# A change to a kernel

A Trainium2 kernel in raw Bass. Each change is traced through the code before it is run; then its result is given, and at the end why.

## The inputs

From the reference program:

~~~python
D_MODEL = 4096
BATCH = 1
SEQ = 256
DEPTH = 1
HEAD_DIM = 128
W_A = D_MODEL // 4
W_B = D_MODEL // 2
W_C = D_MODEL - W_A - W_B
D_MIX = W_A + W_B + W_C
H_A = W_A // HEAD_DIM
DQK_A = HEAD_DIM // 2
DV_A = HEAD_DIM
GATE_CAP = 15.0
H_B = W_B // HEAD_DIM
HKV_B = 4
Q_LORA = 896
IDX_H = 16
IDX_D = 64
TOPK = 256
QBLK = 128
H_C = W_C // HEAD_DIM
DK_C = HEAD_DIM
DV_C = HEAD_DIM
CONV_K = 4
CHUNK = 64
EPS = 1e-6
IN_SPLITS = (H_A * DQK_A, H_A * DQK_A, W_A, H_A, H_A, W_A, W_A,
             Q_LORA, HKV_B * HEAD_DIM, HKV_B * HEAD_DIM, IDX_D, IDX_H, W_B,
             3 * W_C, H_C, H_C, W_C)
N_IN = sum(IN_SPLITS)
kernel_name = "hymba_style_mlstm_dsa_gdn_hybrid"
_drawn_inputs = setup_inputs
def setup_inputs(seed: int = 0) -> dict:
    key = jax.random.key(seed)
    ks = jax.random.split(key, 18)
    f32 = jnp.float32
    L = DEPTH
    def nrm(k, shape, scale):
        return scale * jax.random.normal(k, shape, f32)
    x = jax.random.normal(ks[0], (BATCH, SEQ, D_MODEL), f32)
    norm_g = 1.0 + nrm(ks[1], (L, D_MODEL), 0.02)
    w_in = nrm(ks[2], (L, D_MODEL, N_IN), D_MODEL ** -0.5)
    w_out = nrm(ks[3], (L, D_MIX, D_MODEL), D_MIX ** -0.5)
    m_ib = nrm(ks[4], (L, H_A), 0.1)
    m_fb = 3.0 + nrm(ks[5], (L, H_A), 0.5)
    m_norm_g = 1.0 + nrm(ks[6], (L, W_A), 0.02)
    a_cq_g = 1.0 + nrm(ks[7], (L, Q_LORA), 0.02)
    a_wuq = nrm(ks[8], (L, Q_LORA, W_B), Q_LORA ** -0.5)
    a_wuqi = nrm(ks[9], (L, Q_LORA, IDX_H * IDX_D), Q_LORA ** -0.5)
    a_qn_g = 1.0 + nrm(ks[10], (L, HEAD_DIM), 0.02)
    a_kn_g = 1.0 + nrm(ks[11], (L, HEAD_DIM), 0.02)
    a_ki_g = 1.0 + nrm(ks[12], (L, IDX_D), 0.02)
    a_ki_b = nrm(ks[13], (L, IDX_D), 0.02)
    d_conv_w = nrm(ks[14], (L, CONV_K, 3 * W_C), CONV_K ** -0.5)
    d_a_log = jnp.log(jax.random.uniform(ks[15], (L, H_C), f32, 1.0, 16.0))
    dt = jnp.exp(jax.random.uniform(ks[16], (L, H_C), f32, math.log(1e-3), math.log(1e-1)))
    d_dt_bias = dt + jnp.log(-jnp.expm1(-dt))
    d_norm_g = 1.0 + nrm(ks[17], (L, DV_C), 0.02)
    return {"x": x, "norm_g": norm_g, "w_in": w_in, "w_out": w_out,
            "m_ib": m_ib, "m_fb": m_fb, "m_norm_g": m_norm_g,
            "a_cq_g": a_cq_g, "a_wuq": a_wuq, "a_wuqi": a_wuqi, "a_qn_g": a_qn_g,
            "a_kn_g": a_kn_g, "a_ki_g": a_ki_g, "a_ki_b": a_ki_b,
            "d_conv_w": d_conv_w, "d_a_log": d_a_log, "d_dt_bias": d_dt_bias, "d_norm_g": d_norm_g}
def setup_inputs(seed=0):
    import zlib
    import numpy as np
    out = dict(_drawn_inputs(seed))
    spreads = {}
    factors = {'norm_g': 3.459,
     'm_ib': 8.0,
     'm_norm_g': 8.0,
     'a_cq_g': 7.461,
     'a_qn_g': 8.0,
     'a_kn_g': 8.0,
     'a_ki_g': 7.654,
     'a_ki_b': 8.0,
     'd_norm_g': 8.0}
    for name, (base, spread) in spreads.items():
        noise = np.random.default_rng([zlib.crc32(name.encode()), seed]).standard_normal(out[name].shape)
        drawn = base * np.exp(spread * noise) if base else spread * noise
        out[name] = jnp.asarray(drawn.astype(out[name].dtype))
    for name, factor in factors.items():
        out[name] = (out[name] * factor).astype(out[name].dtype)
    return out
~~~

## The kernel

This version passes the check below. Parts that the changes do not touch are left out, as marked.

~~~python
from contextlib import ExitStack
import concourse.bass as bass
from concourse import mybir
F32 = mybir.dt.float32
F32R = mybir.dt.float32r
BF16 = mybir.dt.bfloat16
ALU = mybir.AluOpType
ACT = mybir.ActivationFunctionType
AX_X = mybir.AxisListType.X
P = 128
D = 4096
SEQ = 256
M = SEQ // P
KT = D // P
HEAD = 128
W_A, W_B, W_C = D // 4, D // 2, D // 4
H_A, H_B, H_C = W_A // HEAD, W_B // HEAD, W_C // HEAD
# ... lines 18 to 28 left out
BIG = 3.3e38
C_AQ = 0
C_AK = C_AQ + H_A * DQK
C_AV = C_AK + H_A * DQK
C_AI = C_AV + W_A
C_AO = C_AI + 2 * H_A
C_AZ = C_AO + W_A
C_BCQ = C_AZ + W_A
C_BK = C_BCQ + Q_LORA
C_BV = C_BK + HKV * HEAD
C_BKI = C_BV + HKV * HEAD
C_BZ = C_BKI + IDX_D + IDX_H
C_CQKV = C_BZ + W_B
C_CB = C_CQKV + 3 * W_C
C_CZ = C_CB + 2 * H_C
N_IN = C_CZ + W_C
G_AI, G_AF, G_CB, G_CA, G_KI, G_WI, G_W = 0, 8, 16, 24, 32, 96, 112
R_NORM, R_CQ, R_QN, R_KN, R_KIG, R_KIB, R_MN, R_DN, R_N = 0, 32, 39, 40, 41, 42, 43, 51, 52
N_TAP = CONV_K * 3 * W_C // P
CH = 3 * W_C // P
RAW_BUFS = 4
SPLIT_BUFS = 4
AHEAD = SPLIT_BUFS - 1
X_AHEAD = 2
NX = KT // 2
X_PARTS = [(0, SEQ), (SEQ, 512)] + [(q, q + 512) for q in range(512, D, 512)]
RSQRT = 1597463007.0
NEWTON = 3
LEVELS = 7
UNITS = [(hg, m) for hg in range(H_C // 4) for m in range(M)]
USES = {"par": 2, "gt": 2, "gb": 1, "kx": 1, "conv": 1, "cn": 1, "ca": 2, "cg": 2, "ct": 1, "cm": 1, "cu": 1, "cv": 1,
        "ck": 1, "cs": 1, "cr": 1, "co": 2, "bt": 1, "bkt": 2, "bit": 2, "bsc": 2, "bqt": 2, "bs": 1, "bp": 1,
        "bo": 1, "at": 2, "ae": 2, "ap": 1, "yt": 1}
def plan():
    wide = 2
    blocks = []
    def block(kind, arg, operand, kts, per, width, matrix, col):
        blocks.append(dict(kind=kind, arg=arg, operand=operand, kts=kts, per=per, width=width, matrix=matrix,
                           col=col))
    full = list(range(KT))
    def project(kind, arg, col, width=512):
        block(kind, arg, "h", full, wide, width, "w_in", col)
    for j in range(6):
        project("conv", j, C_CQKV + 512 * j)
    project("gates", 512, C_BCQ + 512, Q_LORA - 512 + G_W)
    for j in range(2):
        project("silu", W_A + W_B + 512 * j, C_CZ + 512 * j)
    project("cq", 0, C_BCQ)
    project("bkv", 0, C_BK)
    project("bkv", 512, C_BV)
    for j in range(4):
        project("silu", W_A + 512 * j, C_BZ + 512 * j)
    for j in range(2):
        block("bi", j, "cq", list(range(QKT)), wide, 512, "wuqi", 512 * j)
    for j in range(4):
        project(("ao", "az")[j // 2], 512 * (j % 2), (C_AO, C_AZ)[j // 2] + 512 * (j % 2))
        block("bq", j, "cq", list(range(QKT)), wide, 512, "wuq", 512 * j)
    project("aqk", 0, C_AQ)
    project("aqk", 1, C_AK)
    project("av", 0, C_AV)
    project("av", 1, C_AV + 512)
    kt_a = W_A // P
    for n in range(D // 512):
        block("out1", n, "y", full[kt_a:], wide, 512, "w_out", 512 * n)
    for n in range(D // 512):
        block("out2", n, "y", full[:kt_a], wide, 512, "w_out", 512 * n)
    chunks, last = [], []
    for b, blk in enumerate(blocks):
        for i in range(0, len(blk["kts"]), blk["per"]):
            chunks.append((b, blk["kts"][i:i + blk["per"]]))
        last.append(len(chunks) - 1)
    woven = [[] for _ in chunks]
    def end(kind, arg=0):
        return next(last[b] for b, x in enumerate(blocks) if x["kind"] == kind and x["arg"] == arg)
    def weave(at, pieces, every=1):
        for piece in pieces:
            woven[at] += [] if piece is None else piece if isinstance(piece, list) else [piece]
            at += every
        return at
    for b, x in enumerate(blocks):
# ... lines 109 to 117 stand in the diff
    for u, (hg, m) in enumerate(UNITS):
# ... lines 119 to 146 stand in the diff
        for i, (name, arg) in enumerate(slot):
            slot[i] = (name, arg, use)
            order[name] = order.get(name, 0) + 1
            use += USES.get(name, 0)
    return blocks, chunks, last, woven, use
def hybrid_kernel(nc, x, norm_g, w_in, w_out, m_ib, m_fb, m_norm_g, a_cq_g, a_wuq, a_wuqi, a_qn_g, a_kn_g,
                  a_ki_g, a_ki_b, d_conv_w, d_a_log, d_dt_bias, d_norm_g, out):
    blocks, chunks, last, woven, _ = plan()
    U0 = NX + 1
    matrix = {
        "w_in": w_in[0].rearrange("(kt p) n -> p kt n", p=P),
        "w_out": w_out[0].rearrange("(kt p) n -> p kt n", p=P),
        "wuq": a_wuq[0].rearrange("(kt p) n -> p kt n", p=P),
        "wuqi": a_wuqi[0].rearrange("(kt p) n -> p kt n", p=P),
    }
    x_dram = x[0].rearrange("(m p) d -> p m d", p=P)
    out_dram = out[0].rearrange("(m p) d -> p m d", p=P)
    with ExitStack() as ctx:
        def sb(name, shape, dt=F32, stack=ctx):
            return stack.enter_context(nc.sbuf_tensor(name, shape, dt))
        def sem(name):
            return ctx.enter_context(nc.semaphore(name))
        def region(names):
            with ExitStack() as stack:
                return [sb(n, s, d, stack) for n, s, d in names]
        acc = [[ctx.enter_context(nc.psum_tensor(f"acc{b}{m}", [P, 512], F32)) for m in range(M)] for b in range(2)]
        mix = [ctx.enter_context(nc.psum_tensor(f"mix{b}", [P, 512], F32)) for b in range(4)]
        op_hi = sb("op_hi", [P, KT, SEQ], F32R)
        op_lo = sb("op_lo", [P, KT, SEQ], F32R)
        w_raw = sb("w_raw", [P, RAW_BUFS, 1024])
        w_hi = sb("w_hi", [P, SPLIT_BUFS, 1024], F32R)
        w_lo = sb("w_lo", [P, SPLIT_BUFS, 1024], F32R)
        _, csq_hi, _, csq_lo = region([("y_0", [P, W_A + 1024], F32), ("csq_hi", [P, 2, 512], F32R),
                                       ("y_1", [P, D - 1024], F32), ("csq_lo", [P, 2, 512], F32R)])
        y = sb("y", [P, M, D])
        kv = sb("kv", [P, M, 1024])
        ident = sb("ident", [P, P])
        ones = sb("ones", [P, P], F32R)
        sel = sb("sel", [8, 8, P], F32R)
        level = sb("level", [P, LEVELS, P], BF16)
        tri = sb("tri", [P, 2, P], BF16)
        cap = sb("cap", [P, P], BF16)
        low = sb("low", [P, P], BF16)
        par = sb("par", [P, R_N + N_TAP])
        small = sb("small", [P, M, G_W])
        rows_r, = region([("rows_r", [8, 6, SEQ], F32R)])
        rows = sb("rows", [8, 6, SEQ])
        gcol = sb("gcol", [P, 9, 8])
        gder = sb("gder", [P, 6, 8])
        hcol = sb("hcol", [8, 8])
        eps = sb("eps", [P, 1])
        ssq = sb("ssq", [P, M, NX // M])
        rstd = sb("rstd", [P, M])
        newton = sb("newton", [P, 8])
        newton2 = sb("newton2", [P, 8])
        newton_act = sb("newton_act", [P, 1])
        st = sb("st", [P, 48])
        kiT = sb("kiT", [P, SEQ])
        xs, norm_in = region([("xs", [P, M, D], F32), ("norm_in", [P, P], F32)])
        _, par_in, tap_in = region([("xs_", [P, M, D + P], F32), ("par_in", [P, P], F32), ("tap_in", [P, P], F32)])
        cT, c_kb, c_gam, c_at, c_bt, c_u, c_v, c_kd = region(
            [("cT", [P, CH, SEQ], F32)] + [(n, [P, 4, P], F32) for n in
             ("c_kb", "c_gam", "c_at", "c_bt", "c_u", "c_v", "c_kd")])
        c_s = c_kd
        kdup = kv[:, 1, 512:512 + SEQ].rearrange("p (m d) -> p m d", m=M)
        cq_hi, cq_lo, qs, b_sq, b_qT, b_kT, sc, b_s, b_p, b_pT, top8 = region(
            [("cq_hi", [P, QKT, SEQ], F32R), ("cq_lo", [P, QKT, SEQ], F32R), ("qs", [P, M, 512], F32),
             ("b_sq", [P, 1024], F32), ("b_qT", [P, 4, SEQ], F32), ("b_kT", [P, HKV, SEQ], F32),
             ("sc", [P, 3 * P], F32), ("b_s", [P, 512], F32), ("b_p", [P, 512], F32),
             ("b_pT", [P, 4, P], F32), ("top8", [P, 8], F32)])
        a_s, a_qT, a_kT, a_v, a_m, a_p, a_h, a_sq, acc0 = region(
            [("a_s", [P, M, 512], F32), ("a_qT", [P, 4, SEQ], F32), ("a_kT", [P, 4, SEQ], F32),
             ("a_v", [P, M, H_A, HEAD + 1], F32), ("a_m", [P, 3 * P], F32), ("a_p", [P, 3 * P], F32),
             ("a_h", [P, M, P], F32), ("a_sq", [P, P], F32), ("acc0", [P, M, W_A], F32)])
        par_in_ready = sem("par_in_ready")
        norm_in_ready = sem("norm_in_ready")
        x_ready = [sem(f"x_ready{q}") for q in range(len(X_PARTS))]
        raw_ready = [sem(f"raw_ready{b}") for b in range(RAW_BUFS)]
        const_ready = sem("const_ready")
        pool_step = sem("pool_step")
# ... lines 227 to 277 left out
        def raw_dmas(c):
# ... lines 279 to 283 left out
            if blk["kind"] == "gates":
                g0 = blk["width"] - G_W
                return [(dst[:, :, g:g + w], src[:, :, col:col + w]) for g, col, w in
                        ((0, blk["col"], g0), (g0 + G_AI, C_AI, 2 * H_A), (g0 + G_CB, C_CB, 2 * H_C),
# ... lines 288 to 328 left out
        def _(sp):
# ... lines 330 to 341 left out
            for c in range(1, NX - 2):
# ... lines 343 to 355 left out
            for c in range(NX - 2, len(chunks)):
# ... lines 357 to 364 left out
        def _(pool):
# ... lines 366 to 397 left out
            wait_read(pool, "bo", (HKV - 1, 2))
            for n in range(D // 512):
                if 512 * n == W_A:
                    for i in range(12, 16):
                        wait_read(pool, "yt", i)
# ... lines 403 to 408 left out
        def _(pe):
# ... lines 410 to 413 left out
            def chunk(c):
# ... lines 415 to 427 left out
                for i, kt, ms in order:
# ... lines 429 to 431 left out
                    if blk["operand"] == "cq":
                        wait_read(pe, "bt", kt // 2)
                    if blk["kind"] in ("out1", "out2") and blk["arg"] == 0:
                        wait_read(pe, "yt", kt // 2)
# ... lines 436 to 473 left out
            def conv(i, use):
                wait_stored(pe, "conv", i // 2)
# ... lines 476 to 481 left out
            def cn(i, use):
# ... lines 483 to 535 left out
            def cv(u, use):
# ... lines 537 to 541 left out
            def ck(u, use):
# ... lines 543 to 547 left out
            def cs(u, use):
                hg, m = UNITS[u]
                wait_read(pe, "co", u - 1, 1)
                heads4(use, lambda a: cT[:, 8 + 4 * hg + a, m * P:m * P + P], lambda a: c_s[:, a, :])
            def cr(u, use):
                wait_read(pe, "cu", (u, LEVELS - 1))
                wait_read(pe, "cv" if UNITS[u][1] == 0 else "cs", u)
                heads4(use, lambda a: c_u[:, a, :], lambda a: c_v[:, a, :])
            def co(u, use):
                hg, m = UNITS[u]
                wait_read(pe, "cr", u)
                heads4(use, lambda a: c_bt[:, a, :], lambda a: c_v[:, a, :])
                if m == 0:
                    wait_read(pe, "ck", u)
# ... lines 562 to 564 left out
            def bt(i, use):
# ... lines 566 to 582 left out
            def bkt(_, use):
                pe.wait_ge(bk_norm, 2)
                turn8(use, kv[:, :, 0:512])
            def bit(j, use):
                wait_stored(pe, "bi", j)
                turn8(use, qs)
            def bsc(arg, use):
                j, p = arg
                wait_read(pe, "kx", 0)
                wait_read(pe, "bit", j, p // 2)
# ... lines 593 to 602 left out
            def bs(arg, use):
                g, v = arg
                for i in range(2):
                    wait_read(pe, "bkt", 0, i)
# ... lines 607 to 616 left out
            def bp(arg, use):
                g, v = arg
                pe.wait_ge(b_exp, 3 * g + v + 1)
                wait_emptied(pe, use)
                for i in range(4):
                    ins = turn(bank(use)[:, i * P:i * P + P], b_p[:, i * P:i * P + P])
                end_fill(ins, use)
            def bo(arg, use):
                g, v = arg
                wait_read(pe, "bp", arg)
                wait_emptied(pe, use)
                for i in range(4):
                    val = kv[:, 0 if v == 0 else i % 2, 512 + g * P:512 + g * P + P]
                    o = i if v == 0 else i // 2
                    ins = nc.tensor.matmul(bank(use)[:, o * P:o * P + P], b_pT[:, i, :], val,
                                           start=(v == 0 or i % 2 == 0), stop=(v == 0 or i % 2 == 1))
                end_fill(ins, use)
            def at(j, use):
                wait_stored(pe, "aqk", j)
                turn8(use, a_s)
            def ae(h, use):
                half = slice(64 * (h % 2), 64 * (h % 2) + 64)
                for i in range(2):
                    wait_read(pe, "at", 0, i)
                    wait_read(pe, "at", 1, i)
                for i in range(2):
                    wait_emptied(pe, use + i)
                    b = bank(use + i)
                    if i == 0:
                        ins = spread(b[:, 0:SEQ], h, rows_r[:, 0, :], rows_r[:, 1, :])
                    else:
                        nc.tensor.matmul(b[:, 0:SEQ], a_kT[half, h // 2, 0:P], a_qT[half, h // 2, :], start=True,
                                         stop=True)
                        ins = nc.tensor.matmul(b[:, SEQ:3 * P], a_kT[half, h // 2, P:SEQ],
                                               a_qT[half, h // 2, P:SEQ], start=True, stop=True)
                    end_fill(ins, use + i)
            def ap(h, use):
                wait_read(pe, "ae", h, 1)
                pe.wait_ge(a_one, 1)
                wait_stored(pe, "av", 1)
                wait_emptied(pe, use)
                w = HEAD + 1
                b = bank(use)
                nc.tensor.matmul(b[:, 0:w], a_p[:, 0:P], a_v[:, 0, h, :], start=True, stop=True)
                nc.tensor.matmul(b[:, 256:256 + w], a_p[:, P:2 * P], a_v[:, 0, h, :], start=True, stop=False)
                end_fill(nc.tensor.matmul(b[:, 256:256 + w], a_p[:, 2 * P:3 * P], a_v[:, 1, h, :], start=False,
                                          stop=True), use)
            def yt(i, use):
                if i < 4:
                    pe.wait_ge(a_y, H_A)
                elif i < 12:
                    wait_read(pe, "bo", (HKV - 1, 2))
                else:
                    pe.wait_ge(c_y, len(UNITS))
                wait_emptied(pe, use)
                for j in range(2):
                    for m in range(M):
                        ins = turn(bank(use)[:, j * SEQ + m * P:j * SEQ + m * P + P],
                                   y[:, m, (2 * i + j) * P:(2 * i + j) * P + P])
                end_fill(ins, use)
            def par_columns(_, use):
                pe.wait_ge(par_in_ready, PAR_DMAS)
                wait_emptied(pe, use)
                end_fill(turn(bank(use)[:, 0:R_N - R_CQ], par_in[0:R_N - R_CQ, :], R_N - R_CQ), use)
                wait_emptied(pe, use + 1)
                end_fill(turn(bank(use + 1)[:, 0:N_TAP], tap_in[0:N_TAP, :], N_TAP), use + 1)
            pieces = dict(par=par_columns, gt=gt, gb=gb, kx=kx, conv=conv, cn=cn, ca=ca, cg=cg, ct=ct, cm=cm, cu=cu, cv=cv, ck=ck,
                          cs=cs, cr=cr, co=co, bt=bt, bkt=bkt, bit=bit, bsc=bsc, bqt=bqt, bs=bs, bp=bp, bo=bo,
                          at=at, ae=ae, ap=ap, yt=yt)
            def x_columns(i):
                use = 1 + i
                pe.wait_ge(x_ready[i if i < 2 else i // 2 + 1], 16)
                wait_emptied(pe, use)
                for j in range(2):
                    for m in range(M):
                        ins = turn(bank(use)[:, j * SEQ + m * P:j * SEQ + m * P + P],
                                   xs[:, m, (2 * i + j) * P:(2 * i + j) * P + P])
                end_fill(ins, use)
            pe.wait_ge(const_ready, 1)
            pe.wait_ge(norm_in_ready, 16)
            end_fill(turn(bank(0)[:, 0:R_CQ], norm_in[0:R_CQ, :], R_CQ), 0)
            for i in range(X_AHEAD):
# ... lines 699 to 706 stand in the diff
                    if name in pieces:
                        pieces[name](arg, U0 + use)
        @block.scalar
        def _(act):
            steps = [0]
            func = nc.scalar.activation
            def step(ins):
                steps[0] += 1
                ins.then_inc(act_step, 1)
                act.wait_ge(act_step, steps[0])
            def done_bank(ins, use):
                ins.then_inc(emptied[use % 4], 1)
            def split_hi(c):
                act.wait_ge(raw_ready[c % RAW_BUFS], raw_count(c))
                if c >= SPLIT_BUFS:
                    d = c - SPLIT_BUFS
                    b = chunks[d][0]
                    if d == last[b]:
                        act.wait_ge(acc_ready, b + 1)
                    else:
                        act.wait_ge(split_used, d + 1 - b)
                n = len(chunks[c][1]) * blocks[chunks[c][0]]["width"]
                func(split_ap(w_hi, c), w_raw[:, c % RAW_BUFS, 0:n], ACT.Copy).then_inc(hi_ready, 1)
            def evac(b, _):
                blk = blocks[b]
                kind, arg, w = blk["kind"], blk["arg"], blk["width"]
                if kind in ("out1", "out2"):
                    return
                act.wait_ge(rstd_ready, 1)
                act.wait_ge(acc_ready, b + 1)
                if kind in ("silu", "ao", "az"):
                    for m in range(M):
                        dst = acc[b % 2][m][:] if kind == "az" else y[:, m, arg:arg + 512]
                        ins = func(dst, acc[b % 2][m][:], ACT.Sigmoid if kind == "ao" else ACT.Silu,
                                   scale=rstd[:, m:m + 1])
                        if m == 0:
                            step(ins)
                    ins.then_inc(az_ready if kind == "az" else acc_read[b % 2], 1)
                    return
                for m in range(M):
                    src = acc[b % 2][m][:, 0:w]
                    if kind == "gates":
                        func(small[:, m, :], src[:, w - G_W:w], ACT.Copy, scale=rstd[:, m:m + 1])
                        dst, src = y[:, m, arg:arg + w - G_W], src[:, 0:w - G_W]
                    elif kind == "conv":
                        dst = conv_stage(arg)[:, m, :]
                    elif kind == "cq":
                        dst = y[:, m, 0:w]
                    elif kind == "bkv":
                        dst = kv[:, m, arg:arg + w]
                    elif kind in ("bi", "bq"):
                        dst = qs[:, m, :]
                    elif kind == "aqk":
                        dst = a_s[:, m, :]
                    else:
                        dst = a_v[:, m, 4 * arg:4 * arg + 4, 0:HEAD]
                        src = src.rearrange("p (h d) -> p h d", h=4)
                    if kind in ("bi", "bq"):
                        ins = func(dst, src, ACT.Copy)
                    else:
                        ins = func(dst, src, ACT.Copy, scale=rstd[:, m:m + 1])
                    if m == 0:
                        step(ins)
                ins.then_inc(acc_read[b % 2], 1)
            def gt(_, use):
                wait_filled(act, use)
                act.wait_ge(head_ready, 1)
                b = bank(use)
                func(rows[:, 0, :], b[0:8, 0:SEQ], ACT.Tanh, bias=hcol[:, 4:5], scale=1 / GATE_CAP).then_inc(g_act, 1)
                done_bank(func(rows[:, 1, :], b[0:8, SEQ:2 * SEQ], ACT.Tanh, bias=hcol[:, 5:6],
                               scale=1 / GATE_CAP), use)
                act.wait_ge(emptied[use % 4], use // 4 + 1)
                func(rows[:, 1, :], rows[:, 1, :], ACT.Exp, scale=-GATE_CAP)
                wait_filled(act, use + 1)
                b = bank(use + 1)
                func(rows[:, 3, :], b[0:8, 0:SEQ], ACT.Exp, scale=-1.0).then_inc(g_act, 1)
                ins = func(rows[:, 2, :], b[0:8, SEQ:2 * SEQ], ACT.Identity, bias=hcol[:, 3:4])
                done_bank(ins, use + 1)
                act.wait_ge(emptied[(use + 1) % 4], (use + 1) // 4 + 1)
                func(rows[:, 1, :], rows[:, 1, :], ACT.Ln, bias=1.0).then_inc(g_act, 1)
# ... lines 787 to 803 left out
            def conv(i, use):
# ... lines 805 to 811 left out
                wait_read(act, "conv", i)
                t = cT[:, 2 * i:2 * i + 2, :].rearrange("p c t -> p (c t)")
                func(t, t, ACT.Silu).then_inc(conv_ready, 1)
            def csq(i, use):
# ... lines 816 to 819 left out
                if i >= 2:
                    wait_filled(act, use_of["cn", i - 2])
                func(csq_hi[:, i % 2, :], c_square(i), ACT.Copy).then_inc(c_sq, 1)
            def cn(i, use):
                wait_filled(act, use)
                done_bank(func(c_norm(i), bank(use)[:], ACT.Ln, bias=eps[:]), use)
            def ce(i, use):
                wait_read(act, "cn", i)
# ... lines 828 to 840 left out
            def cv(u, use):
# ... lines 842 to 847 left out
            def ck(u, use):
# ... lines 849 to 854 left out
            def cr(u, use):
                wait_filled(act, use)
                done_bank(func(c_v[:].rearrange("p a b -> p (a b)"), bank(use)[:], ACT.Copy), use)
            def co(u, use):
# ... lines 859 to 868 left out
                wait_read(act, "co", u)
                func(c_gam[:].rearrange("p a b -> p (a b)"), c_at[:].rearrange("p a b -> p (a b)"),
                     ACT.Square).then_inc(c_osq, 1)
            def bn(_, use):
# ... lines 873 to 879 left out
            def bt(i, use):
# ... lines 881 to 890 left out
            def bkn(_, use):
# ... lines 892 to 897 left out
            def bkt(_, use):
# ... lines 899 to 902 left out
            def bit(j, use):
# ... lines 904 to 907 left out
            def bsc(arg, use):
# ... lines 909 to 921 left out
            def bs(arg, use):
# ... lines 923 to 929 left out
            def bp(arg, use):
                wait_filled(act, use)
                done_bank(func(b_pT[:].rearrange("p a b -> p (a b)"), bank(use)[:], ACT.Copy), use)
            def at(j, use):
# ... lines 934 to 938 left out
            def ae(h, use):
                wait_read(act, "ae", h)
# ... lines 941 to 949 left out
            def yt(i, use):
# ... lines 951 to 957 left out
            pieces = dict(evac=evac, gt=gt, g2=g2, g4=g4, gb=gb, gs=gs, conv=conv, csq=csq, cn=cn, ce=ce, ca=ca, ct=ct, cv=cv,
                          ck=ck, cr=cr, co=co, bn=bn, bt=bt, bkn=bkn, bqn=bqn, bkt=bkt, bit=bit, bsc=bsc, bqt=bqt,
                          bs=bs, bp=bp, at=at, ae=ae, ap=ap, yt=yt)
# ... lines 961 to 977 left out
            for c in range(AHEAD):
                if c < X_AHEAD:
                    x_hi(c)
                split_hi(c)
            for c in range(len(chunks)):
                if c + AHEAD < len(chunks):
                    split_hi(c + AHEAD)
                if c + X_AHEAD < NX:
                    x_hi(c + X_AHEAD)
                if c < NX - 1:
                    x_square(c)
                    if c == NX - 2:
# ... lines 990 to 998 left out
        def _(dve):
# ... lines 1000 to 1121 left out
            def conv(i, use):
# ... lines 1123 to 1132 left out
            def csq(i, use):
# ... lines 1134 to 1182 left out
            def cs(u, use):
                hg, m = UNITS[u]
                wait_filled(dve, use)
                wait_read(dve, "cv", u)
# ... lines 1187 to 1191 left out
            def co(u, use):
# ... lines 1193 to 1195 left out
                wait_read(dve, "co", u, 1)
# ... lines 1197 to 1202 left out
            def cy(u, use):
# ... lines 1204 to 1210 left out
            def bn(_, use):
# ... lines 1212 to 1216 left out
            def bt(i, use):
# ... lines 1218 to 1236 left out
            def bkn(_, use):
# ... lines 1238 to 1240 left out
            def bsc(arg, use):
                j, p = arg
                for s in range(2):
                    h = 8 * j + 2 * p + s
                    wait_read(dve, "bsc", arg, s)
# ... lines 1246 to 1290 left out
            def bs(arg, use):
# ... lines 1292 to 1302 left out
            def bo(arg, use):
# ... lines 1304 to 1312 left out
            def at(j, use):
                if j == 0:
                    vec.memset(a_v[:, :, :, HEAD:HEAD + 1], 1.0).then_inc(a_one, 1)
            def ae(h, use):
# ... lines 1317 to 1334 left out
            def ay(h, use):
# ... lines 1336 to 1344 left out
            def yt(i, use):
# ... lines 1346 to 1360 left out
            pieces = dict(par=par_columns, evac=evac, g1=g1, g3=g3, gb=gb, gs=gs, kn=kn, kr=kr, kd=kd, kx=kx, conv=conv, csq=csq, ce=ce, ca=ca, cg=cg, cm=cm, cu=cu, cs=cs,
                          co=co, cy=cy, bn=bn, bt=bt, bkn=bkn, bqn=bqn, bsc=bsc, btk=btk, bts=bts, bs=bs, bo=bo, at=at, ae=ae, ap=ap, ay=ay,
                          yt=yt)
# ... lines 1364 to 1375 left out
            for c in range(AHEAD):
                if c < X_AHEAD:
                    x_lo(c)
                split_lo(c)
            for c in range(len(chunks)):
                if c + AHEAD < len(chunks):
                    split_lo(c + AHEAD)
                if c + X_AHEAD < NX:
                    x_lo(c + X_AHEAD)
                if c == NX - 1:
                    dve.wait_ge(ss_ready, NX)
# ... lines 1387 to 1412 left out
~~~

## The check

Each version is built for the chip and then run in the instruction-level simulator with its race detector on. The run must end, and the outputs must be finite and agree with the reference within bounds. A version can fail by a data race, a semaphore race, a deadlock, NaN or inf, wrong values, a read of memory that it has not written, or a refusal by the build. The simulator fills memory that was never written with NaN and refuses most reads of bytes that still belong to an earlier tile. The race detector takes semaphore waits and drains, with what follows from them, as order. Queue order serves between TensorE's matmuls and transposes, except in the row-tile case below; on another engine it does not order a compute instruction's write after an earlier compute instruction's read, whatever the distance. It also counts as data races, when nothing orders them, two engines on one PSUM bank and 32-partition quadrant, reads included; two matmuls from different row tiles of one tiling mode into one bank and quadrant; and two Pool instructions in which different Q7 cores both read or both write the same 16 partitions, the cores being counted from each operand's start partition. A wait on an engine's compute instruction covers its earlier compute instructions. Most reads of SBUF or PSUM bytes last written under another tensor's name are refused, padding included.

## Change 1, to the kernel above

~~~diff
--- before.py
+++ after.py
@@ -109,9 +109,10 @@
         woven[last[b]].append(("evac", b))
     woven[NX - 1].append(("par", 0))
     for j in range(6):
-        at = weave(end("conv", j) + 2, [("conv", 2 * j), ("conv", 2 * j + 1)], 6)
-    for i in range(10):
-        at = weave(at, [([("csq", i)] if i < 8 else []) + ([("cn", i - 2)] if i > 1 else [])])
+        at = weave(end("conv", j) + 2, [[("conv", 2 * j), ("conv", 2 * j + 1)]], 6)
+    for i in range(0, 10, 2):
+        at = weave(at, [[piece for k in (i, i + 1) for piece in
+                         ([("csq", k)] if k < 8 else []) + ([("cn", k - 2)] if k > 1 else [])]], 2)
     g_end = weave(max(at, end("gates", 512) + 2), [(name, 0) for name in ("gt", "g1", "g2", "g3", "g4", "gb", "gs")], 2)
     at = max(weave(at + 1, [("ce", i) for i in range(8)]), g_end)
     weave(at + 4, [("kn", 0), ("kr", 0), ("kd", 0), ("kx", 0)], 3)
@@ -119,28 +120,33 @@
         at = weave(at, [("ca", u), None, ("cg", u), None])
         for lv in range(1, LEVELS):
             at = weave(at, [("ct", (u, lv)), ("cm", (u, lv)), ("cu", (u, lv))])
-        at = weave(at, [("cv", u), ("ck", u) if m == 0 else ("cs", u), ("cr", u), ("co", u), ("cy", u), None])
+        at = weave(at, [[("cv", u), ("ck", u) if m == 0 else ("cs", u)], None, ("cr", u), ("co", u), ("cy", u), None])
     at = max(at, end("bkv", 512) + 1)
-    at = weave(at, [("bn", 0), None, None, ("bkn", 0), None, None] + [("bt", i) for i in range(4)] + [("bkt", 0)])
+    at = weave(at, [("bn", 0), None, None, ("bkn", 0), None, None] + [[("bt", 0), ("bt", 1)], None, [("bt", 2), ("bt", 3)], None,
+                                                                          ("bkt", 0)])
     assert at <= end("silu", W_A + 512 * 3) + 1, (at, end("silu", W_A + 512 * 3))
-    at = weave(end("bi", 0) + 1, [("bit", 0)] + [("bsc", (0, p)) for p in range(4)])
-    at = weave(max(at, end("bi", 1) + 1), [("bit", 1)] + [("bsc", (1, p)) for p in range(4)])
+    for j in range(2):
+        at = weave(max(at, end("bi", j) + 1), [("bit", j), [("bsc", (j, 0)), ("bsc", (j, 1))], None,
+                                               [("bsc", (j, 2)), ("bsc", (j, 3))], None])
     for m in range(M):
         at = weave(at, [("btk", (m, i)) for i in range(0, TOPK // 8, 3 - m)] + [("bts", (m, 0)), ("bts", (m, 1))])
     assert at <= end("bq", 0) + 1, (at, end("bq", 0))
     for g in range(HKV):
         at = weave(end("bq", g) + 1, [("bqn", g), None, None, ("bqt", g)])
         for v in range(3):
-            at = weave(at, [("bs", (g, v)), None, ("bp", (g, v)), ("bo", (g, v))])
+            at = weave(at, [[("bo", (g, v - 1)), ("bs", (g, v))] if v else ("bs", (g, v)), None, ("bp", (g, v))])
+        at = weave(at, [("bo", (g, 2))])
     assert at <= end("aqk", 0) + 1, (at, end("aqk", 0))
     weave(end("aqk", 0) + 1, [("at", 0)])
     weave(end("aqk", 1) + 1, [("at", 1)])
     first = end("av", 0) + 1
-    weave(first + 4, [("yt", i) for i in range(4, 16)])
+    weave(first + 4, [[("yt", i), ("yt", i + 1)] for i in range(4, 16, 2)], 2)
     at = end("av", 1) + 2
     for h in range(H_A):
-        at = weave(at, [("ae", h), None, None, ("ap", h), None, None, ("ay", h), None])
-    at = weave(at + 1, [("yt", i) for i in range(4)], 2)
+        at = weave(at, [[("ap", h - 1), ("ae", h)] if h else ("ae", h), None, None, None,
+                        [("ay", h - 1)] if h else None, None, None])
+    at = weave(at, [("ap", H_A - 1), None, None, ("ay", H_A - 1), None])
+    at = weave(at + 1, [[("yt", i), ("yt", i + 1)] for i in range(0, 4, 2)], 3)
     assert at <= end("out1", 7), (at, end("out1", 7))
     use, order = 0, {}
     for slot in woven:
@@ -699,8 +705,9 @@
                 x_columns(i)
             for c in range(len(chunks)):
                 chunk(c)
-                if c + X_AHEAD < NX:
+                if c % 2 == 0 and c + X_AHEAD < NX:
                     x_columns(c + X_AHEAD)
+                    x_columns(c + X_AHEAD + 1)
                 if c == NX:
                     pe.wait_ge(const_ready, 2)
                 for name, arg, use in woven[c]:
~~~

### Trace

1. The hunks, in the diff's order.
 - conv: pieces 2j and 2j+1 share a slot; `at` after the loop moves earlier.
 - csq/cn: two indices per slot, step 2 (csq_hi/csq_lo buffers, mix banks).
 - Units: cv and ck/cs share a slot, followed by a None.
 - bt pairs and bsc pairs share slots.
 - bs/bp/bo: bo(g, v-1) joins the slot of bs(g, v).
 - yt(4..15): pairs every 2 slots from `first + 4` (y, mix banks, op_hi/op_lo).
 - ae/ap/ay: ap(h-1) sits with ae(h), and ay(h-1) comes after ae(h).
 - yt(0..3): pairs.
 - PE loop: two `x_columns` on even c.

2. Slot numbers. A full block has 32/2 = 16 chunks and a cq block has 4. The ends are: conv j at 16j+15, gates 111, cq 159, bkv 175 and 191, last silu 255, bi 259 and 263, bq 283, 303, 323, 343, aqk 359 and 375, av 391 and 407, out1 503.

3. x_columns. NX = 16. The prologue does 0 and 1; c = 0 does 2, 3; c = 6 does 8, 9; c = 12 does 14, 15; at c = 14, 16 < 16 is false. All sixteen are issued once, in order. Could the earlier odd one block? `use = 1 + i` with i = c+3 gives use c+4, whose bank was last use c, that is x_columns(c-1), or for c = 0 the norm_in transpose. ACT's x_hi(c-1) and VectorE's x_lo(c-1), which empties the bank, sit in their loop trips c-3, or in their prologues, so they need nothing later. `x_ready[i // 2 + 1]` is the same index for i = c+2 and c+3, so no new load is awaited. This closes.

4. conv and csq. conv(10), conv(11) land at 97 and `at` becomes 103 instead of 109. The csq slots are 103 [csq0, csq1], 105 [csq2, cn0, csq3, cn1], and so on to 111 [cn6, cn7]. The flattened order csq2, cn0, csq3, cn1 equals the old one. `wait_filled(act, use_of["cn", i - 2])` in csq(2) awaits PE's cn(0), which depends on csq(0), an earlier piece. No cycle arises.
 csq_hi lies over y columns 2048..3071 of m = 0; the silu evacuations into those columns are at 239 and 255, well after. The gates evacuation at 111 writes columns 512..895. This closes.

5. Gates and units. gt..gs run at 113..125, ce at 114..121, and units start at 127 rather than 133. kn..kx sit at the same offset from the units, with kx at 140, before the bkv evacuation at 191 that rewrites kdup's bytes. A unit still takes 4 + 18 + 6 = 28 slots, in unchanged order. cy(0) is at 153, after the silu evacuations at 127 and 143. Units end at 239.

6. bn is at 239, bkn at 242, bt pairs at 245 and 247, bkt at 249, and `at` = 250 <= 256. bit(0) is at max(250, 260) = 260, the bsc pairs at 261 and 263, and bit(1) at 265, leaving `at` = 270 as before; the btk weave is therefore unchanged. evac of bi 1 is first in slot 263, after bit(0). Piece order is kept.

7. bs/bp/bo for g = 0: bs0 288, bp0 290, [bo0, bs1] 291, bp1 293, [bo1, bs2] 294, bp2 296, bo2 297. The flat order is the old one. For g = 3 `at` = 344 + 14 = 358 <= 360. The assertion holds.

8. ae/ap/ay. The new flat order is ae0, ap0, ae1, ay0, ap1, ae2, ay1. Can ae(1) overwrite a_p under ap(0)? PE issues ap(0) before ae(1)'s matmuls, and matmuls complete in program order; a reader that awaits ae(1)'s fill is behind ap(0). a_h is written by ap, and ap(1) follows ay(0). Whether ae and ay share scratch on VectorE lies in left-out lines. The end is 409 + 56 + 5 = 470, the yt pairs are at 471 and 474, and `at` = 477 <= 503. The visible part closes.

9. yt(4..15). `first` = 392, the first chunk of av 1, whose operand is "h" with `full` as its kts. So chunk 392+k reads op_hi and op_lo at kt 2k and 2k+1. The out blocks read operand "y" after `wait_read(pe, "yt", kt // 2)`, so yt(i) rewrites kt 2i and 2i+1 of the same operand storage: op_hi/op_lo hold all 32 kts once, and no other buffer for y's transposes is printed.
 Before: yt(i) was in slot 396 + (i-4) = 392+i, so PE ran its transposes right after chunk 392+i, the last reader of those two kts. The bank's fill then covered that reading, since the Trainium skill states that MATMULs start and complete in program order on TensorE.

10. After the change: yt4, yt5 in slot 396; yt6, yt7 in 398; yt10, yt11 in 402; yt14, yt15 in 406. For even i the slot is still 392+i. For odd i it is 391+i: yt5 is in slot 396, but kt 10 and 11 are read by chunk 397; yt11 is in 402, with kt 22, 23 read by chunk 403; yt15 is in 406, with kt 30, 31 read by chunk 407.

11. Is there something that holds ACT or DVE back until chunk 397 has read? PE's yt waits for `bo`, `c_y` or `a_y`, then `wait_emptied`, and ends with `end_fill`; none involves chunk 397. chunk(397) follows on PE with no printed wait that orders it against yt5's evacuation; the printed `wait_read(pe, "yt", ...)` is for out1/out2 only. The split for chunk 397 was issued by ACT at its trip 394, before slot 396, so that wait orders nothing either. The bodies of yt on ACT and DVE (lines 951 to 957 and 1346 to 1360) are left out; a further wait there cannot be excluded, but the exact old alignment, slot 392+i for yt(i), supplied the ordering without one.

12. Consequence: ACT's write of op_hi kt 10, 11 and DVE's write of op_lo race with chunk 397's matmul reads. If the write lands first, av 1 multiplies y's columns instead of h's, and the values would be wrong as well. The six odd pieces 5, 7, ..., 15 share this.

13. Weighing. The schedule hunks elsewhere keep flat order or stay behind visible waits, and the assertions hold. The yt pairing moves six evacuations ahead of the last h reads of the same op_hi/op_lo bytes. The forecast is a data race between the yt writes and the av 1 matmuls, reported before the outputs are compared; the remaining doubt is an unseen wait in the yt bodies.

Verdict before the run: it fails with a data race (chance of passing: 23 in 100).

### Result

The version failed with a data race.

~~~text
RaceCondition: Single-core race (core 0)
WRITE(op_hi) without proper synchronization with prior op READ(op_hi) which is PE instruction #5566, but this WRITE is only synchronized with PE instructions through #5564.
Prior Instruction I-7841 :  PE Matmult out=[dt.float32@acc10_set:[[512, 128], [1, 512]]] in=[dt.float32r@w_lo_set+1024:[[4096, 128], [1, 512]], dt.float32r@op_hi_set+2560:[[8192, 128], [1, 128]]] start_tensor_calc=False stop_tensor_calc=False tile_size=(128, 128) tile_position=(0, 0) 
Current Instruction I-11840 : ACT Activation wait:S[filled2]>=57 out=[dt.float32r@op_hi_set+2560:[[8192, 128], [1, 256]]] in=[dt.float32@mix2_set:[[512, 128], [1, 256]], 0, 1, 0] func=ActivationFunctionType.Copy 
~~~

## Trying a fix

Steps 9 to 12 found it. `op_hi_set+2560` is kt 10, which yt(5) rewrites; `w_lo_set+1024` is buffer 1, so PE #5566 belongs to chunk 397, while `filled2 >= 57` reaches only #5564. Each pair must follow its odd member's chunk; moving the weave's start supplies that.

~~~diff
--- before.py
+++ after.py
@@ -141,5 +141,5 @@
     weave(end("aqk", 1) + 1, [("at", 1)])
     first = end("av", 0) + 1
-    weave(first + 4, [[("yt", i), ("yt", i + 1)] for i in range(4, 16, 2)], 2)
+    weave(first + 5, [[("yt", i), ("yt", i + 1)] for i in range(4, 16, 2)], 2)
     at = end("av", 1) + 2
     for h in range(H_A):
~~~

The pairs now stand in slots 397, 399, up to 407, so each odd piece follows chunk 392+i and each even piece comes one chunk later than needed. Every fill then covers the last h reads. yt(15) still precedes chunk 408 of out1 and ae(0) at 409, and the order of the yt pieces is unchanged. The remaining risk is the later ae, ap and ay reordering, whose scratch use rests on left-out lines and which this race may have hidden. Chance of passing: 80 in 100.

The patched version passed the check.

The run confirms that starting the `yt` weave at `first + 5` removes the race and that no second fault stood behind it in the check; the patched version was not run on a chip. The patch cures the fault and keeps the pairs, with the `yt` pieces in unchanged order. It gives up one slot: `yt` 4, 6, ..., 14 come a chunk later than their own reads require. The ae, ap and ay hunk passed with the rest but was not tested alone.

## Why change 1 failed

The deciding rule is the check's: a wait on an engine's compute instruction covers its earlier compute instructions, and no later ones. Before the change, `yt(i)` stood in slot 392+i, behind the chunk that last reads its kts, so the wait for the bank's fill covered that read.

A chip can be harmed: the Trainium skill's architecture overview says engines run in parallel and synchronize only through semaphores, so y can replace h before the matmul reads it.

The trace in hindsight. The forecast of a data race was right. Step 10 decided it: "yt5 is in slot 396, but kt 10 and 11 are read by chunk 397", the very pair in the message. Steps 9 and 12 hold with it.

Step 11 left open a further wait in the left-out bodies of `yt`; the result settles that doubt for ACT. The second access in step 12, VectorE's write of `op_lo`, is not named by the message, and the lines that make it are left out; if it too waits for the bank's fill, the later slots order it in the same way, and the patched version passed. The doubt in step 8 over scratch shared by `ae` and `ay` is settled only as far as the check: the patched version keeps that hunk and passes.

To carry over. When a schedule change moves a piece that overwrites an operand in place to an earlier slot, as pairing does here, compute which chunk last reads its bytes. Check that its slot is not before that chunk, or that some other wait orders the write after that read.
